# A change to a kernel

A Trainium2 kernel in Tile. Each change is traced through the code before it is run; then its result is given, and at the end why.

## The inputs

From the reference program:

~~~python
D_MODEL = 1024
BATCH = 1
SEQ = 2048
DEPTH = 1
D_MIX = D_MODEL
CONV_CH = D_MIX // 2
CONV_WIDTH = 31
FOX_HEADS = 8
FOX_HEAD_DIM = 64
FOX_WIDTH = FOX_HEADS * FOX_HEAD_DIM
Q_BLOCK = 128
N_MEM = 256
MEM_HEADS = 4
MEM_HEAD_DIM = 128
MEM_INNER = MEM_HEADS * MEM_HEAD_DIM
D_FF = 4 * D_MODEL
EPS = 1e-6
NEG_INF = -1e30
IN_COLS = 2 * CONV_CH + 3 * FOX_WIDTH + FOX_HEADS
kernel_name = "hymba_conformer_fox_sandwich_memory"
_drawn_inputs = setup_inputs
def setup_inputs(seed: int = 0) -> dict:
    key = jax.random.key(seed)
    ks = jax.random.split(key, 24)
    nrm = lambda k, shape, fan_in: jax.random.normal(k, shape, jnp.float32) * (fan_in ** -0.5)
    gain = lambda k, shape: 1.0 + 0.05 * jax.random.normal(k, shape, jnp.float32)
    small = lambda k, shape: 0.02 * jax.random.normal(k, shape, jnp.float32)
    L = DEPTH
    return {
        "x": jax.random.normal(ks[0], (BATCH, SEQ, D_MODEL), jnp.float32),
        "mem": jax.random.normal(ks[1], (BATCH, N_MEM, D_MODEL), jnp.float32),
        "norm_mix_pre": gain(ks[2], (L, D_MODEL)),
        "norm_mix_post": gain(ks[3], (L, D_MODEL)),
        "w_in": nrm(ks[4], (L, D_MODEL, IN_COLS), D_MODEL),
        "b_forget": jax.random.uniform(ks[5], (L, FOX_HEADS), jnp.float32, 1.0, 5.0),
        "conv_w": nrm(ks[6], (L, CONV_WIDTH, CONV_CH), CONV_WIDTH),
        "conv_b": small(ks[7], (L, CONV_CH)),
        "conv_ln_g": gain(ks[8], (L, CONV_CH)),
        "conv_ln_b": small(ks[9], (L, CONV_CH)),
        "w_out": nrm(ks[10], (L, D_MIX, D_MODEL), D_MIX),
        "norm_mem_pre": gain(ks[11], (L, D_MODEL)),
        "norm_mem_post": gain(ks[12], (L, D_MODEL)),
        "norm_memkv": gain(ks[13], (L, D_MODEL)),
        "w_mq": nrm(ks[14], (L, D_MODEL, MEM_INNER), D_MODEL),
        "w_mk": nrm(ks[15], (L, D_MODEL, MEM_INNER), D_MODEL),
        "w_mv": nrm(ks[16], (L, D_MODEL, MEM_INNER), D_MODEL),
        "w_mo": nrm(ks[17], (L, MEM_INNER, D_MODEL), MEM_INNER),
        "norm_mlp_pre": gain(ks[18], (L, D_MODEL)),
        "norm_mlp_post": gain(ks[19], (L, D_MODEL)),
        "w_up": nrm(ks[20], (L, D_MODEL, D_FF), D_MODEL),
        "w_down": nrm(ks[21], (L, D_FF, D_MODEL), D_FF),
    }
def setup_inputs(seed=0):
    import zlib
    import numpy as np
    out = dict(_drawn_inputs(seed))
    spreads = {}
    factors = {'conv_ln_b': 4.148}
    for name, (base, spread) in spreads.items():
        noise = np.random.default_rng([zlib.crc32(name.encode()), seed]).standard_normal(out[name].shape)
        drawn = base * np.exp(spread * noise) if base else spread * noise
        out[name] = __import__('jax').numpy.asarray(drawn.astype(out[name].dtype))
    for name, factor in factors.items():
        out[name] = (out[name] * factor).astype(out[name].dtype)
    return out
~~~

## The kernel

This version passes the check below. Parts that the changes do not touch are left out, as marked.

~~~python
from contextlib import ExitStack
import numpy as np
import concourse.bass as bass
import concourse.tile as tile
from concourse import mybir
from concourse._compat import with_exitstack
from concourse.masks import make_identity
F32 = mybir.dt.float32
F32R = mybir.dt.float32r
AF = mybir.ActivationFunctionType
ALU = mybir.AluOpType
AX = mybir.AxisListType
PSUM = bass.MemoryType.PSUM
DRAM = bass.MemoryType.DRAM
P = 128
S = 2048
D = 1024
KT = D // P
TC = 512
NCH = S // TC
HALF = 1024
NH = 8
DH = 64
CONV = 31
PAD = CONV - 1
CCH = 512
NMEM = 256
MH = 4
DFF = 4096
EPS = 1e-6
NEG = -1e30
QB = 256
BUFS = {
    "wr": 2, "wh": 2, "wl": 2, "xh": 1, "xl": 1,
    "mk": 6, "bk": 7, "vk": 1,
    "mu": 5, "bu": 2, "bp": 2,
    "ms": 4, "bs": 3, "vs": 3,
    "mm": 2, "sc": 2, "pt": 2, "o": 1, "stat": 1,
}
MAIN = dict(k="mk", u="mu", u2="mu", s="ms", ps="mm", tp="mm", pv="mm", w=("wh", "wl"))
SIDE = dict(k="bk", u="bu", u2="bp", s="bs", ps="sc", tp="pt", pv="o", w=("xh", "xl"))
class Trunk:
    def __init__(self, ctx, tc, ins, out):
        self.tc = tc
        self.nc = tc.nc
        self.i = ins
        self.out = out
        self.n = 0
        pool = lambda name, **kw: ctx.enter_context(tc.tile_pool(name=name, bufs=1, **kw))
        self.cpool = pool("const")
        self.sb = pool("sb")
        self.pp = pool("ps", space=PSUM)
        self.dr = pool("dr", space=DRAM)
    def _t(self, pool, shape, dt, tag, bufs, name):
        self.n += 1
        return pool.tile(shape, dt, name=f"{name}_{self.n}", tag=tag, bufs=bufs)
    def tile(self, tag, shape, dt=F32, name="t"):
        return self._t(self.sb, shape, dt, tag, BUFS[tag], name)
    def ps(self, tag, shape=(P, TC)):
        return self._t(self.pp, list(shape), F32, tag, BUFS[tag], tag)
    def st(self, shape, dt=F32, name="st"):
        return self._t(self.sb, shape, dt, "st", 16, name)
    def dram(self, shape, dt=F32, name="d"):
        self.n += 1
        return self.dr.tile(shape, dt, name=f"{name}_{self.n}", tag=f"{name}_{self.n}")
    def load(self, dst, src):
        self.nc.gpsimd.dma_start(dst, src)
    def store(self, dst, src):
        self.nc.sync.dma_start(dst, src)
    def add(self, out, a, b):
        self.nc.vector.tensor_tensor(out=out, in0=a, in1=b, op=ALU.add)
    def mul(self, out, a, b):
        self.nc.vector.tensor_tensor(out=out, in0=a, in1=b, op=ALU.mult)
    def split(self, hi, lo, x):
        self.nc.scalar.copy(hi, x)
        self.nc.vector.tensor_tensor(out=lo, in0=x, in1=hi.bitcast(F32), op=ALU.subtract)
    def scaled_split(self, hi, lo, x, s):
        self.nc.scalar.activation(hi, x, AF.Copy, scale=s)
        self.nc.vector.scalar_tensor_tensor(
            out=lo, in0=x, scalar=s, in1=hi.bitcast(F32), op0=ALU.mult, op1=ALU.subtract)
    def weight(self, src, shape, into=None, g=MAIN):
        raw = self.tile("wr", [P] + shape, F32, "wr")
        self.nc.sync.dma_start(raw, src)
        if into is None:
            hi, lo = [self.tile(t, [P] + shape, F32R, t) for t in g["w"]]
        else:
            hi, lo = into
        self.split(hi, lo, raw)
        return hi, lo
    def wtiles(self, src, g=MAIN):
        wh, wl = self.weight(src, [KT, P], g=g)
        return [(wh[:, k], wl[:, k]) for k in range(KT)]
    def mm3(self, ps, lhs, rhs, first=True, last=True):
        mm = self.nc.tensor.matmul
        n = len(lhs)
        for j, ((ah, al), (bh, bl)) in enumerate(zip(lhs, rhs)):
            mm(ps, ah, bh, start=first and j == 0, stop=False)
            mm(ps, ah, bl, start=False, stop=False)
            mm(ps, al, bh, start=False, stop=last and j == n - 1)
    def square_sum(self, ss, x, first, tag):
        if first:
            self.nc.scalar.activation(ss, x, AF.Square)
        else:
            sq = self.tile(tag, list(x.shape), name="sq")
            self.nc.scalar.activation(sq, x, AF.Square)
            self.add(ss, ss, sq)
    def token_mean(self, ss, ones, w=TC):
        ps = self.ps("stat")
        n = w // P
        for t in range(n):
            self.nc.tensor.matmul(ps[:, t : t + 1], ss[:, t * P : (t + 1) * P], ones[:, 0:1],
                                  start=True, stop=True)
        return ps[:, :n]
    def token_rstd(self, ss, ones, w=TC):
        m = self.token_mean(ss, ones, w)
        r = self.st([P, w // P], name="rstd")
        self.nc.scalar.activation(r, m, AF.Sqrt, bias=self.eps, scale=1.0)
        self.nc.vector.reciprocal(r, r)
        return r
    def spread(self, r, tag):
        n = r.shape[1]
        dg = self.tile(tag, [P, n, P], name="diag")
        self.mul(dg, self.ident.unsqueeze(1).to_broadcast([P, n, P]), r.unsqueeze(2).to_broadcast([P, n, P]))
        ps = self.ps("stat")
        self.nc.tensor.matmul(ps[:, : n * P], self.ones, dg.rearrange("p n q -> p (n q)"), start=True, stop=True)
        return ps[:, : n * P]
    @staticmethod
    def ktiles(hl):
        his, los = hl
        return [(his[k // 4][:, k % 4], los[k // 4][:, k % 4]) for k in range(KT)]
    def pair8(self, w, name, tags):
        ts = [self.tile(tag, [P, 4, w], F32R, name) for tag in tags]
        return ts[0::2], ts[1::2]
    def setup(self):
        nc, i = self.nc, self.i
        ct = lambda shape, name, dt=F32: self.cpool.tile(shape, dt, name=name)
        self.ident = ct([P, P], "ident")
        make_identity(nc, self.ident)
        self.ones = ct([P, P], "ones")
        nc.vector.memset(self.ones, 1.0)
        self.onesD = ct([P, 1], "onesD")
        nc.vector.memset(self.onesD, 1.0 / D)
        self.onesC = ct([P, P], "onesC")
        nc.vector.memset(self.onesC, 1.0 / CCH)
        self.eps = ct([P, 1], "eps")
        nc.vector.memset(self.eps, EPS)
        self.g = ct([P, 7, KT], "gains")
        self.cw = ct([P, 4, CONV], "convw")
        self.cvec = ct([P, 3, 4], "cvec")
        self.bf = ct([NH, 1], "bf")
        self.wf = ct([P, KT, 64], "wf", F32R)
        self.carry = ct([NH, 1], "carry")
        self.rs = {c: ct([P, NH, 4], f"rs{c}") for c in range(NCH)}
        self.d_u = [self.dram([P, PAD + S], name="du") for _ in range(4)]
        self.d_cu = [self.dram([P, 4, TC], name="dcu") for _ in range(NCH)]
        self.d_att = [[self.dram([P, TC], name="datt") for _ in range(NCH)] for _ in range(4)]
        self.d_k = [[self.dram([2, 2, DH, HALF], name="dk") for _ in range(2)] for _ in range(4)]
        self.d_q = [[self.dram([2, 2, DH, TC], name="dq") for _ in range(NCH)] for _ in range(4)]
        self.d_v = [self.dram([NH, P, 8, P], name="dv") for _ in range(2)]
        self.d_nc = [self.dram([NH, HALF], name="dnc") for _ in range(2)]
        self.d_rs = [self.dram([NH, TC], name="drs") for _ in range(NCH)]
        self.d_mk = self.dram([P, MH, 2, NMEM], name="dmk")
        self.d_mv = self.dram([P, 2, 2, MH * P], name="dmv")
        self.d_x1 = [self.dram([P, KT, TC], name="dx1") for _ in range(NCH)]
        self.d_x2 = [self.dram([P, KT, TC], name="dx2") for _ in range(NCH)]
    def setup_late(self):
        nc, i = self.nc, self.i
        self.load(self.cw, i["conv_w"])
        self.load(self.cvec, i["cvec"])
        self.load(self.bf, i["b_forget"])
        nc.vector.memset(self.wf.bitcast(F32), 0.0)
        raw = self.tile("vs", [P, KT, NH], name="wfraw")
        self.load(raw, i["w_f"])
        nc.scalar.copy(self.wf[:, :, 0:NH], raw)
        nc.vector.tensor_tensor(out=self.wf[:, :, 32 : 32 + NH], in0=raw,
                                in1=self.wf[:, :, 0:NH].bitcast(F32), op=ALU.subtract)
        z = self.st([P, PAD], name="zpad")
        nc.vector.memset(z, 0.0)
        for t in range(4):
            self.store(self.d_u[t][:, :PAD], z)
    def mem_load(self):
        m = [self.tile("bu", [P, 4, NMEM], name="mem") for _ in range(2)]
        for b in range(2):
            self.nc.sync.dma_start(m[b], self.i["mem"][4 * b : 4 * b + 4].rearrange("k p t -> p k t"))
        return m
    def x_load(self, c, dma, tag):
        xs = []
        for b in range(2):
            t = self.tile(tag, [P, 4, TC], name="x")
            dma(t, self.i["x"][4 * b : 4 * b + 4, :, c * TC : (c + 1) * TC].rearrange("k p t -> p k t"))
            xs.append(t)
        return xs
    def normed(self, out, xs, g, w, tags, stag="ms"):
        nc = self.nc
        ss = self.tile(stag, [P, w], name="nss")
        for k in range(KT):
            self.square_sum(ss, xs[k // 4][:, k % 4], k == 0, stag)
        yield 4
        r = self.spread(self.token_rstd(ss, self.onesD, w), stag)
        yield 1
        hl = self.pair8(w, "h", tags)
        for k in range(KT):
            x = xs[k // 4][:, k % 4]
            nc.vector.scalar_tensor_tensor(out=x, in0=x, scalar=g[:, k : k + 1], in1=r,
                                           op0=ALU.mult, op1=ALU.mult)
            if k % 2:
                sl = slice(k % 4 - 1, k % 4 + 1)
                self.split(hl[0][k // 4][:, sl], hl[1][k // 4][:, sl], xs[k // 4][:, sl])
                yield 2.4
        out.extend(self.ktiles(hl))
    def mem_stage(self, mt):
        nc, i = self.nc, self.i
        mk = self.tile("bk", [P, MH, 2, NMEM], F32R, name="mk")
# ... lines 214 to 220 left out
        mv = self.tile("bk", [P, 2, 2, MH * P], F32R, name="mv")
        pss = [self.ps("sc") for _ in range(2)]
# ... lines 223 to 232 left out
    def mix_in(self, h, ht, late=None):
# ... lines 234 to 239 left out
        for b in range(2):
            wv = []
            for q in range(2):
                wv.append([self.tile("mu", [P, 4, 256], F32R, name="wv") for _ in range(2)])
                self.weight(i["w_v"][b, q], [4, 256], wv[q])
            wk = [(wv[k // 4][0][:, k % 4], wv[k // 4][1][:, k % 4]) for k in range(KT)]
            for t in range(8):
# ... lines 247 to 249 left out
                v = self.tile("ms", [P, 4, 2, DH], F32R, name="v")
# ... lines 251 to 256 left out
    def glu(self, h, t, ht, late):
# ... lines 258 to 260 left out
        for j in range(2):
# ... lines 262 to 266 left out
            sig = self.tile("ms", [P, TC], name="sig")
# ... lines 268 to 284 left out
    def qk(self, h, t, ht):
        nc, i = self.nc, self.i
        for base in (12, 8):
            w = self.wtiles(i["w_in"][base + t])
            for j in range(2):
                ps = self.ps("mm")
                self.mm3(ps, w, ht[j])
                o = self.tile("mu", [P, 2, TC], F32R, name="qk")
# ... lines 293 to 298 left out
    def conv_push(self, c, t):
        nc = self.nc
        box = {}
        def begin():
            if t == 0:
                self.acc = self.tile("vk", [P, 4, TC], name="acc")
            box["u"] = u = self.tile("vs", [P, PAD + TC], name="cu")
            self.load(u, self.d_u[t][:, c * TC : (c + 1) * TC + PAD])
            nc.vector.tensor_scalar(
                out=self.acc[:, t], in0=u[:, 0:TC], scalar1=self.cw[:, t, 0:1],
                scalar2=self.cvec[:, 0, t : t + 1], op0=ALU.mult, op1=ALU.add)
        def tap(w):
            a = self.acc[:, t]
            nc.vector.scalar_tensor_tensor(
                out=a, in0=box["u"][:, w : w + TC], scalar=self.cw[:, t, w : w + 1], in1=a,
                op0=ALU.mult, op1=ALU.add)
# ... lines 315 to 319 left out
    def conv_norm(self, c):
        nc = self.nc
        acc = self.acc
        box = {}
        def mean():
            tot = self.tile("vs", [P, TC], name="tot")
            t2 = self.tile("vs", [P, TC], name="tot2")
            self.add(tot, acc[:, 0], acc[:, 1])
            self.add(t2, acc[:, 2], acc[:, 3])
            self.add(tot, tot, t2)
            box["mu"] = self.ps("stat")
            nc.tensor.matmul(box["mu"], self.onesC, tot, start=True, stop=True)
        def center(t):
            if t == 0:
                box["ss"] = self.tile("vs", [P, TC], name="lss")
            a = acc[:, t]
            nc.vector.tensor_tensor(out=a, in0=a, in1=box["mu"], op=ALU.subtract)
            self.square_sum(box["ss"], a, t == 0, "vs")
            if t == 3:
                box["r"] = self.token_rstd(box["ss"], self.onesC)
        def finish(t):
            if t == 0:
                box["r"] = self.spread(box["r"], "vs")
            a = acc[:, t]
            self.mul(a, a, box["r"])
            nc.scalar.activation(a, a, AF.Silu, bias=self.cvec[:, 2, t : t + 1],
                                 scale=self.cvec[:, 1, t : t + 1])
            if t == 3:
                self.store(self.d_cu[c], acc)
        self.bg.insert(0, (c, 1.8, mean))
        for t in range(4):
            self.bg.insert(1 + t, (c, 1.2, lambda t=t: center(t)))
        for t in range(4):
            self.bg.insert(5 + t, (c, 0.9, lambda t=t: finish(t)))
    def gate(self, h, ht):
        nc = self.nc
        W = HALF
        z, e, u, ln = [self.tile("mu", [NH, W], name="gate") for _ in range(4)]
# ... lines 358 to 369 left out
        nc.scalar.activation(e, e, AF.Exp, scale=-1.0)
# ... lines 371 to 384 left out
    def attend(self, chunks):
        nc = self.nc
        L = TC * (chunks[-1] + 1)
        small = L <= HALF
        pend = None
        for hd in range(NH):
            t, e = hd // 2, hd % 2
            if small:
                kv = self.tile("bk", [P, 2, L], F32R, name="kv")
                ks, v = kv[:, 0], kv[:, 1].rearrange("p (t d) -> p t d", d=P)
            else:
                ks = self.tile("bk", [P, L], F32R, name="ks")
                v = self.tile("bk", [P, L // P, P], F32R, name="vv")
            bias = self.tile("bk", [P, L], name="bias")
            for g in range((L + HALF - 1) // HALF):
                w = min(HALF, L - g * HALF)
                sl = slice(g * HALF, g * HALF + w)
                self.load(ks[:, sl], self.d_k[t][g][e, :, :, :w].rearrange("l d t -> (l d) t"))
                self.load(bias[:, sl], self.d_nc[g][hd : hd + 1, :w].to_broadcast([P, w]))
                self.load(v[:, 8 * g : 8 * g + w // P], self.d_v[g][hd, :, : w // P])
            for c in chunks:
                q = self.tile("bu", [P, 2, TC], F32R, name="q")
                for l in range(2):
                    for r in range(2):
                        self.load(q[r * DH : (r + 1) * DH, l], self.d_q[t][c][e, l])
                for b in range(TC // QB):
                    rows = []
                    sc = self.scores(c, hd, b, ks, bias, q, small, rows)
                    pv = self.values(*pend) if pend is not None else iter(())
                    for cost in sc:
                        yield cost
                        cost = next(sc, None)
                        if cost is not None:
                            yield cost
# ... lines 419 to 424 left out
        for c in chunks:
            flat = self.rs[c].rearrange("p a b -> p (a b)")
            nc.vector.reciprocal(flat, flat)
            ps = self.ps("stat")
            nc.tensor.transpose(ps[:32, :P], flat, self.ident)
            rt = self.tile("bs", [32, P], name="rt")
            nc.scalar.copy(rt, ps[:32, :P])
            self.store(self.d_rs[c].rearrange("a (b c) -> (a b) c", c=P), rt)
    def scores(self, c, hd, b, ks, bias, q, small, rows):
        nc = self.nc
        L = c * TC + (b + 1) * QB
        dg = self.tile("bs", [P, 2, QB], name="dg")
        nc.gpsimd.affine_select(
            out=dg, in_=bias[:, L - QB : L].unsqueeze(1).to_broadcast([P, 2, QB]),
            pattern=[[P, 2], [-1, QB]], compare_op=ALU.is_ge, fill=NEG, base=0, channel_multiplier=1)
        if small:
            pr = self.tile("bk", [P, 2, HALF], name="prow")
            rows += [pr[:, 0, :L], pr[:, 1, :L]]
        else:
            rows += [self.tile("bk", [P, L], name="prow") for _ in range(2)]
        mx = self.st([P, 2, 9], name="mx")
        for t in range(2):
            p = rows[t]
            qs = slice(b * QB + t * P, b * QB + (t + 1) * P)
            n = 0
            for k0 in range(0, L, TC):
                w = min(TC, L - k0)
                ps = self.ps("sc")
                nc.tensor.matmul(ps[:, :w], q[:, 0, qs], ks[:, k0 : k0 + w], start=True, stop=False)
                nc.tensor.matmul(ps[:, :w], q[:, 1, qs], ks[:, k0 : k0 + w], start=False, stop=True)
                d0 = max(L - QB, k0)
                parts = []
                if min(d0, k0 + w) > k0:
                    parts.append((k0, min(d0, k0 + w), bias[:, k0 : min(d0, k0 + w)]))
                if k0 + w == L:
                    parts.append((d0, L, dg[:, t]))
                for (a, z, bi) in parts:
                    nc.vector.tensor_tensor_reduce(
                        out=p[:, a:z], in0=ps[:, a - k0 : z - k0], in1=bi, op0=ALU.add, op1=ALU.max,
                        scale=1.0, scalar=-3e38, accum_out=mx[:, t, n : n + 1])
                    n += 1
                if k0 + w == L:
                    nm = mx[:, t, 8:9]
                    nc.vector.tensor_reduce(nm, mx[:, t, :n], axis=AX.X, op=ALU.max, negate=True)
                    nc.scalar.activation(p, p, AF.Exp, bias=nm, scale=1.0,
                                         accum_out=self.rs[c][:, hd, 2 * b + t : 2 * b + t + 1])
                yield 0.43 * w / TC
    def values(self, c, hd, b, prow, v):
        nc = self.nc
        L = c * TC + (b + 1) * QB
        e = hd % 2
        nk = L // P
        o = self.ps("o")[:, :QB]
        prev = None
        for k0 in range(0, nk + 2, 2):
            cur = None
            if k0 < nk:
# ... lines 482 to 486 left out
                pp = self.tile("bp", [P, 2, 2, QB], F32R, name="pp")
# ... lines 488 to 498 left out
        tmp = self.tile("bs", [P, QB], name="otmp")
        mine, other = slice(e * DH, (e + 1) * DH), slice((1 - e) * DH, (2 - e) * DH)
        nc.scalar.copy(tmp[mine], o[other])
        self.add(tmp[mine], o[mine], tmp[mine])
        self.store(self.d_att[hd // 2][c][mine, b * QB : (b + 1) * QB], tmp[mine])
    def take_y(self, ps, ys, f, g, ss, tag):
        self.nc.scalar.activation(ys[f // 4][:, f % 4], ps, AF.Copy, scale=g[:, f : f + 1])
        self.square_sum(ss, ps, f == 0, tag)
    def residual(self, g, ys, ss, xsrc, dst):
        r = self.token_rstd(ss, self.onesD)
        yield 1.5
        r = self.spread(r, g["s"])
        yield 1
        for k in range(KT):
            y = ys[k // 4][:, k % 4]
            x = self.tile(g["s"], [P, TC], name="xr")
            self.load(x, xsrc(k))
            self.mul(y, y, r)
            self.add(y, y, x)
            if k % 4 == 3:
                self.store(dst[:, k - 3 : k + 1], ys[k // 4])
            yield 1.2
    def mix_out(self, c, g):
        nc, i = self.nc, self.i
        hl = self.pair8(TC, "cat", [g["k"]] * 4)
        cu = self.tile(g["k"], [P, 4, TC], name="cu")
        self.load(cu, self.d_cu[c])
        self.split(hl[0][0], hl[1][0], cu)
        yield 2.2
        at = self.tile(g["k"], [P, 4, TC], name="at")
        for t in range(4):
            self.load(at[:, t], self.d_att[t][c])
            rb = self.tile(g["s"], [P, TC], name="rb")
            for e in range(2):
                self.load(rb[e * DH : (e + 1) * DH],
                          self.d_rs[c][2 * t + e : 2 * t + e + 1].to_broadcast([DH, TC]))
            self.mul(at[:, t], at[:, t], rb)
            if t % 2:
                sl = slice(t - 1, t + 1)
                self.split(hl[0][1][:, sl], hl[1][1][:, sl], at[:, sl])
                yield 2.4
        kt = self.ktiles(hl)
        ys = [self.tile(g["k"], [P, 4, TC], name="y") for _ in range(2)]
        ss = self.tile(g["s"], [P, TC], name="ss")
        for f in range(KT):
            w = self.wtiles(i["w_out"][f], g)
            ps = self.ps(g["ps"])
            self.mm3(ps, w, kt)
            self.take_y(ps, ys, f, self.g[:, 1], ss, g["s"])
            yield 5.2
        yield from self.residual(g, ys, ss, lambda k: i["x"][k, :, c * TC : (c + 1) * TC], self.d_x1[c])
        h2 = self.pair8(TC, "h2", [g["k"]] * 4)
        s2 = self.tile(g["s"], [P, TC], name="s2s")
        for k in range(KT):
            x = ys[k // 4][:, k % 4]
            self.scaled_split(h2[0][k // 4][:, k % 4], h2[1][k // 4][:, k % 4], x, self.g[:, 2, k : k + 1])
            self.square_sum(s2, x, k == 0, g["s"])
            yield 1.2
        sc = self.token_rstd(s2, self.onesD)
        nc.vector.tensor_scalar(out=sc, in0=sc, scalar1=float(P) ** -0.5, scalar2=None, op0=ALU.mult)
        yield from self.cross(c, h2, sc, g)
    def cross(self, c, h2, sc, g):
        nc, i = self.nc, self.i
        kt = self.ktiles(h2)
        q2 = [self.tile(g["k"], [P, 2, 2, TC], F32R, name="mq") for _ in range(2)]
        for f in range(MH):
            w = self.wtiles(i["w_mq"][f], g)
            ps = self.ps(g["ps"])
# ... lines 567 to 569 left out
        mk = self.tile(g["k"], [P, MH, 2, NMEM], F32R, name="mk2")
        self.load(mk, self.d_mk)
        mv = self.tile(g["k"], [P, 2, 2, MH * P], F32R, name="mv2")
        self.load(mv, self.d_mv)
        o2 = [self.tile(g["k"], [P, 2, 2, TC], F32R, name="mo") for _ in range(2)]
        os = []
        pend = None
        for hd in range(MH + 1):
            if hd < MH:
                q = q2[hd // 2][:, hd % 2]
                p = self.tile(g["u"], [P, 4, NMEM], name="mp")
                rsum = self.st([P, 4], name="rsum")
                for a in range(2):
                    ps = self.ps(g["ps"])
# ... lines 584 to 602 left out
            if pend is not None:
                pp, ph = pend
                pts = []
                for m in range(2):
# ... lines 607 to 609 left out
                    pt = self.tile(g["u2"], [P, 2, TC], F32R, name="mpt")
# ... lines 611 to 616 left out
                o = o2[ph // 2][:, ph % 2]
                self.split(o[:, 0], o[:, 1], ps)
                os.append((o[:, 0], o[:, 1]))
                yield 1.5
            if hd < MH:
                pend = (p, hd)
        ys = [self.tile(g["k"], [P, 4, TC], name="y2") for _ in range(2)]
        ss = self.tile(g["s"], [P, TC], name="ss2")
        for f2 in range(4):
            wh, wl = self.weight(i["w_mo"][f2], [2, MH, P], g=g)
            for e in range(2):
                f = 2 * f2 + e
                ps = self.ps(g["ps"])
                self.mm3(ps, [(wh[:, e, k], wl[:, e, k]) for k in range(MH)], os)
                self.take_y(ps, ys, f, self.g[:, 4], ss, g["s"])
                yield 2.6
        yield from self.residual(g, ys, ss, lambda k: self.d_x1[c][:, k], self.d_x2[c])
        self.x2[c] = ys
    def mlp_prep(self, c):
        nc = self.nc
        xs = self.x2.pop(c)
        hl = self.pair8(TC, "h3", ["mk"] * 4)
        ss = self.tile("ms", [P, TC], name="ss3")
        for k in range(KT):
            x = xs[k // 4][:, k % 4]
            self.scaled_split(hl[0][k // 4][:, k % 4], hl[1][k // 4][:, k % 4], x, self.g[:, 5, k : k + 1])
            self.square_sum(ss, x, k == 0, "ms")
            yield 1.3
        m = self.token_mean(ss, self.onesD)
        r4 = self.st([P, 4], name="r2")
        nc.vector.tensor_scalar(out=r4, in0=m, scalar1=EPS, scalar2=None, op0=ALU.add)
        nc.vector.reciprocal(r4, r4)
        self.h3[c] = (self.ktiles(hl), r4)
    def mlp(self, c, before=(), ahead=()):
        nc, i = self.nc, self.i
        before, ahead = iter(before), iter(ahead)
        ht, r4 = self.h3.pop(c)
        ys = [self.tile("mk", [P, 4, TC], name="yacc") for _ in range(2)]
        ssy = r2 = None
        def up(f):
            hid = self.tile("mu", [P, 2, TC], F32R, name="hid")
            w = self.wtiles(i["w_up"][f])
            ps = self.ps("mm")
            self.mm3(ps, w, ht)
            r = self.tile("ms", [P, TC], name="relu")
            nc.scalar.activation(r, ps, AF.Relu)
            self.mul(r, r, r)
            self.split(hid[:, 0], hid[:, 1], r)
            return hid[:, 0], hid[:, 1]
        nb = DFF // 512
        hids = []
        for f in range(5):
            hids.append(up(f))
            next(before, None)
            next(before, None)
            yield 5.2
        for _ in before:
            pass
        for blk in range(nb):
            cur, hids = hids[:4], hids[4:]
            if blk == nb - 1:
                r2 = self.tile("ms", [P, TC], name="r2b")
                nc.scalar.copy(r2, self.spread(r4, "ms"))
                ssy = self.tile("ms", [P, TC], name="ssy")
            for o2 in range(4):
                wh, wl = self.weight(i["w_down"][blk, o2], [2, 4, P])
                for e in range(2):
                    o = 2 * o2 + e
                    ps = self.ps("mm")
                    self.mm3(ps, [(wh[:, e, k], wl[:, e, k]) for k in range(4)], cur)
                    y = ys[o // 4][:, o % 4]
                    if blk == 0:
                        nc.scalar.copy(y, ps)
                    else:
                        self.add(y, ps, y)
                    if blk == nb - 1:
                        self.mul(y, y, r2)
                        self.square_sum(ssy, y, o == 0, "ms")
                if blk == nb - 1:
                    for _ in range(3):
                        next(ahead, None)
                yield 5.2
            for f in range(4 * blk + 5, min(4 * blk + 9, DFF // P)):
                hids.append(up(f))
                yield 5.2
        for _ in ahead:
            pass
        self.fin[c] = (ys, ssy)
    def mlp_out(self, c):
        nc = self.nc
        ys, ssy = self.fin.pop(c)
        r = self.spread(self.token_rstd(ssy, self.onesD), "ms")
        yield 1
        for f in range(KT):
            x2 = self.tile("ms", [P, TC], name="x2r")
            self.load(x2, self.d_x2[c][:, f])
            y = ys[f // 4][:, f % 4]
            nc.vector.scalar_tensor_tensor(out=y, in0=y, scalar=self.g[:, 6, f : f + 1], in1=r,
                                           op0=ALU.mult, op1=ALU.mult)
            self.add(y, y, x2)
            if f % 2:
                self.store(self.out[f - 1 : f + 1, :, c * TC : (c + 1) * TC].rearrange("k p t -> p k t"),
                           ys[f // 4][:, f % 4 - 1 : f % 4 + 1])
            yield 1
    def conv_flush(self, c):
        while self.bg and self.bg[0][0] <= c:
            self.bg.pop(0)[2]()
    def drive(self, main, side=(), ratio=1.0, bg=0.0, drain=True):
        side = iter(side)
        tm = ts = tb = 0.0
        for c in main:
            tm += c
            while ts < tm * ratio:
                s = next(side, None)
                if s is None:
                    break
                ts += s
            while self.bg and tb < (tm + ts) * bg:
                _, cost, fn = self.bg.pop(0)
                fn()
                tb += cost
        print("drive", round(tm), round(ts), len(self.bg))
        for s in side if drain else ():
            if s is None:
                break
            ts += s
            while self.bg and tb < (tm + ts) * bg:
                _, cost, fn = self.bg.pop(0)
                fn()
                tb += cost
        print("  drained", round(ts), len(self.bg))
    def run(self):
        nc = self.nc
        self.bg = []
        self.setup()
        self.h3, self.x2, self.fin = {}, {}, {}
        nc.sync.dma_start(self.g, self.i["gains"])
        xs = self.x_load(0, nc.sync.dma_start, "mk")
        mt, h = [], [[] for _ in range(NCH)]
        def chain(*gs):
            for g in gs:
                yield from g
        def norm(c, xs=None):
            if xs is None:
                xs = self.x_load(c, self.load, "bk")
            yield from self.normed(h[c], xs, self.g[:, 0], TC,
                                   ["mk"] * 4 if c % 2 == 0 else ["mk", "mk", "bk", "bk"])
        def mixer(c, g):
            self.conv_flush(c)
            yield from self.mix_out(c, g)
        def memory():
            m = self.mem_load()
            yield from self.normed(mt, m, self.g[:, 3], NMEM, ["mu"] * 4, "bs")
        self.drive(norm(0, xs))
        self.setup_late()
        n1 = norm(1)
        n2 = chain(norm(2), norm(3))
        self.drive(self.mix_in(0, h[:2], n1), bg=0.42)
        self.drive(memory())
        self.drive(self.mem_stage(mt), n2, ratio=1.0)
        self.drive(self.mix_in(1, h[2:]), self.attend([0, 1]), ratio=0.4, bg=0.3)
        done = set()
        def tail():
            yield from self.attend([2])
            for c in (1, 2, 3):
                if c > 1:
                    yield from self.attend([3]) if c == 2 else ()
                yield from mixer(c, SIDE)
                done.add(c)
                while c in self.x2:
                    yield None
        side = tail()
        def prep(c):
            while c not in done:
                next(side)
            yield from self.mlp_prep(c)
        self.drive(mixer(0, MAIN), side, ratio=0.3, bg=0.05, drain=False)
        self.drive(self.mlp_prep(0))
        self.drive(self.mlp(0, (), prep(1)), side, ratio=0.8, bg=0.2, drain=False)
        self.drive(self.mlp(1, self.mlp_out(0), prep(2)), side, ratio=0.98, bg=0.2, drain=False)
        self.drive(self.mlp(2, self.mlp_out(1), prep(3)), side, ratio=0.55, bg=0.2)
        self.drive(self.mlp(3, self.mlp_out(2)))
        self.drive(self.mlp_out(3))
@with_exitstack
def trunk_kernel(ctx: ExitStack, tc: tile.TileContext, *args):
    ins = dict(zip(_NAMES, args))
    Trunk(ctx, tc, ins, args[len(_NAMES)]).run()
_NAMES = ["x", "mem", "gains", "w_in", "w_v", "w_f", "b_forget", "conv_w", "cvec", "w_out",
          "w_mq", "w_mk", "w_mv", "w_mo", "w_up", "w_down"]
def _layout(a):
    tr = lambda w, *s: np.asarray(w)
    f = {n: np.asarray(v)[0] for n, v in a.items()}
    def cols(w):
        k, n = w.shape
        return w.reshape(k // P, P, n // P, P).transpose(2, 1, 0, 3)
    def vec(v):
        return v.reshape(-1, P).T
    L = {}
# ... lines 815 to 834 left out
def kernel(**inputs):
# ... lines 836 to 839 left out
    for name, a in _layout(inputs).items():
        arrays[f"in_{name}_dram"] = a
        args.append(nc.dram_tensor(f"in_{name}_dram", a.shape, mybir.dt.from_np(a.dtype), kind="ExternalInput").ap())
    args.append(nc.dram_tensor("out_0_dram", (KT, P, S), F32, kind="ExternalOutput").ap())
# ... lines 844 to 849 left out
~~~

## The check

Each version is built for the chip and then run in the instruction-level simulator with its race detector on. The run must end, and the outputs must be finite and agree with the reference within bounds. A version can fail by a data race, a semaphore race, a deadlock, NaN or inf, wrong values, a read of memory that it has not written, or a refusal by the build. The simulator fills memory that was never written with NaN and refuses most reads of bytes that still belong to an earlier tile. Tile gives a tile its slot at its first write; tiles of one tag take their slots in the order in which the code first writes them, while other ready work may be reordered; a deadlock over slots is found when the kernel is built.

## Change 1, to the kernel above

~~~diff
--- before.py
+++ after.py
@@ -34,11 +34,12 @@
     "wr": 2, "wh": 2, "wl": 2, "xh": 1, "xl": 1,
     "mk": 6, "bk": 7, "vk": 1,
     "mu": 5, "bu": 2, "bp": 2,
-    "ms": 4, "bs": 3, "vs": 3,
+    "ms": 4, "bs": 3, "vs": 3, "row": 3,
     "mm": 2, "sc": 2, "pt": 2, "o": 1, "stat": 1,
 }
 MAIN = dict(k="mk", u="mu", u2="mu", s="ms", ps="mm", tp="mm", pv="mm", w=("wh", "wl"))
 SIDE = dict(k="bk", u="bu", u2="bp", s="bs", ps="sc", tp="pt", pv="o", w=("xh", "xl"))
+LOG = lambda *a: None
 class Trunk:
     def __init__(self, ctx, tc, ins, out):
         self.tc = tc
@@ -104,25 +105,33 @@
             sq = self.tile(tag, list(x.shape), name="sq")
             self.nc.scalar.activation(sq, x, AF.Square)
             self.add(ss, ss, sq)
-    def token_mean(self, ss, ones, w=TC):
+    def token_rstd(self, ss, scale):
+        ps = self.ps("stat")
+        for t in range(4):
+            self.nc.tensor.matmul(ps[:, t : t + 1], ss[:, t * P : (t + 1) * P], self.sel[0][:, 0, 0:1],
+                                  start=True, stop=True)
+        r = self.st([P, 4], name="rstd")
+        self.nc.scalar.activation(r, ps[:, :4], AF.Sqrt, bias=self.eps, scale=1.0)
+        self.nc.vector.reciprocal(r, r)
+        return r
+    def row_mean(self, ss, sel, w=TC):
         ps = self.ps("stat")
         n = w // P
         for t in range(n):
-            self.nc.tensor.matmul(ps[:, t : t + 1], ss[:, t * P : (t + 1) * P], ones[:, 0:1],
-                                  start=True, stop=True)
-        return ps[:, :n]
-    def token_rstd(self, ss, ones, w=TC):
-        m = self.token_mean(ss, ones, w)
-        r = self.st([P, w // P], name="rstd")
-        self.nc.scalar.activation(r, m, AF.Sqrt, bias=self.eps, scale=1.0)
+            self.nc.tensor.matmul(ps[:n, :P], sel[:, t, :n], ss[:, t * P : (t + 1) * P],
+                                  start=t == 0, stop=t == n - 1)
+        return ps[:n, :P]
+    def row_rstd(self, ss, sel, w=TC):
+        r = self.tile("row", [4, P], name="row")[: w // P]
+        self.nc.scalar.activation(r, self.row_mean(ss, sel, w), AF.Sqrt, bias=self.eps[: w // P], scale=1.0)
         self.nc.vector.reciprocal(r, r)
         return r
-    def spread(self, r, tag):
-        n = r.shape[1]
-        dg = self.tile(tag, [P, n, P], name="diag")
-        self.mul(dg, self.ident.unsqueeze(1).to_broadcast([P, n, P]), r.unsqueeze(2).to_broadcast([P, n, P]))
+    def spread(self, r):
+        n = r.shape[0]
         ps = self.ps("stat")
-        self.nc.tensor.matmul(ps[:, : n * P], self.ones, dg.rearrange("p n q -> p (n q)"), start=True, stop=True)
+        for t in range(n):
+            self.nc.tensor.matmul(ps[:, t * P : (t + 1) * P], self.ident[:n, t : t + 1].to_broadcast([n, P]), r,
+                                  start=True, stop=True)
         return ps[:, : n * P]
     @staticmethod
     def ktiles(hl):
@@ -136,10 +145,15 @@
         ct = lambda shape, name, dt=F32: self.cpool.tile(shape, dt, name=name)
         self.ident = ct([P, P], "ident")
         make_identity(nc, self.ident)
-        self.ones = ct([P, P], "ones")
+        self.ones = ct([P, 1], "ones")
         nc.vector.memset(self.ones, 1.0)
-        self.onesD = ct([P, 1], "onesD")
-        nc.vector.memset(self.onesD, 1.0 / D)
+        self.sel = []
+        for n, v in (("selD", 1.0 / D), ("selC", 1.0 / CCH)):
+            t = ct([P, 4, 4], n)
+            nc.vector.memset(t, 0.0)
+            for j in range(4):
+                nc.vector.memset(t[:, j, j : j + 1], v)
+            self.sel.append(t)
         self.onesC = ct([P, P], "onesC")
         nc.vector.memset(self.onesC, 1.0 / CCH)
         self.eps = ct([P, 1], "eps")
@@ -153,7 +167,7 @@
         self.rs = {c: ct([P, NH, 4], f"rs{c}") for c in range(NCH)}
         self.d_u = [self.dram([P, PAD + S], name="du") for _ in range(4)]
         self.d_cu = [self.dram([P, 4, TC], name="dcu") for _ in range(NCH)]
-        self.d_att = [[self.dram([P, TC], name="datt") for _ in range(NCH)] for _ in range(4)]
+        self.d_att = [self.dram([4, P, TC], name="datt") for _ in range(NCH)]
         self.d_k = [[self.dram([2, 2, DH, HALF], name="dk") for _ in range(2)] for _ in range(4)]
         self.d_q = [[self.dram([2, 2, DH, TC], name="dq") for _ in range(NCH)] for _ in range(4)]
         self.d_v = [self.dram([NH, P, 8, P], name="dv") for _ in range(2)]
@@ -174,7 +188,7 @@
         nc.scalar.copy(self.wf[:, :, 0:NH], raw)
         nc.vector.tensor_tensor(out=self.wf[:, :, 32 : 32 + NH], in0=raw,
                                 in1=self.wf[:, :, 0:NH].bitcast(F32), op=ALU.subtract)
-        z = self.st([P, PAD], name="zpad")
+        z = self.tile("vs", [P, PAD], name="zpad")
         nc.vector.memset(z, 0.0)
         for t in range(4):
             self.store(self.d_u[t][:, :PAD], z)
@@ -196,7 +210,7 @@
         for k in range(KT):
             self.square_sum(ss, xs[k // 4][:, k % 4], k == 0, stag)
         yield 4
-        r = self.spread(self.token_rstd(ss, self.onesD, w), stag)
+        r = self.spread(self.row_rstd(ss, self.sel[0], w))
         yield 1
         hl = self.pair8(w, "h", tags)
         for k in range(KT):
@@ -336,10 +350,10 @@
             nc.vector.tensor_tensor(out=a, in0=a, in1=box["mu"], op=ALU.subtract)
             self.square_sum(box["ss"], a, t == 0, "vs")
             if t == 3:
-                box["r"] = self.token_rstd(box["ss"], self.onesC)
+                box["r"] = self.row_rstd(box["ss"], self.sel[1])
         def finish(t):
             if t == 0:
-                box["r"] = self.spread(box["r"], "vs")
+                box["r"] = self.spread(box["r"])
             a = acc[:, t]
             self.mul(a, a, box["r"])
             nc.scalar.activation(a, a, AF.Silu, bias=self.cvec[:, 2, t : t + 1],
@@ -404,9 +418,8 @@
                 self.load(v[:, 8 * g : 8 * g + w // P], self.d_v[g][hd, :, : w // P])
             for c in chunks:
                 q = self.tile("bu", [P, 2, TC], F32R, name="q")
-                for l in range(2):
-                    for r in range(2):
-                        self.load(q[r * DH : (r + 1) * DH, l], self.d_q[t][c][e, l])
+                for r in range(2):
+                    self.load(q[r * DH : (r + 1) * DH], self.d_q[t][c][e].rearrange("l d t -> d l t"))
                 for b in range(TC // QB):
                     rows = []
                     sc = self.scores(c, hd, b, ks, bias, q, small, rows)
@@ -442,7 +455,7 @@
             rows += [pr[:, 0, :L], pr[:, 1, :L]]
         else:
             rows += [self.tile("bk", [P, L], name="prow") for _ in range(2)]
-        mx = self.st([P, 2, 9], name="mx")
+        mx = self.st([P, 2, 8], name="mx")
         for t in range(2):
             p = rows[t]
             qs = slice(b * QB + t * P, b * QB + (t + 1) * P)
@@ -464,7 +477,7 @@
                         scale=1.0, scalar=-3e38, accum_out=mx[:, t, n : n + 1])
                     n += 1
                 if k0 + w == L:
-                    nm = mx[:, t, 8:9]
+                    nm = mx[:, t, 7:8]
                     nc.vector.tensor_reduce(nm, mx[:, t, :n], axis=AX.X, op=ALU.max, negate=True)
                     nc.scalar.activation(p, p, AF.Exp, bias=nm, scale=1.0,
                                          accum_out=self.rs[c][:, hd, 2 * b + t : 2 * b + t + 1])
@@ -500,43 +513,39 @@
         mine, other = slice(e * DH, (e + 1) * DH), slice((1 - e) * DH, (2 - e) * DH)
         nc.scalar.copy(tmp[mine], o[other])
         self.add(tmp[mine], o[mine], tmp[mine])
-        self.store(self.d_att[hd // 2][c][mine, b * QB : (b + 1) * QB], tmp[mine])
+        self.store(self.d_att[c][hd // 2, mine, b * QB : (b + 1) * QB], tmp[mine])
     def take_y(self, ps, ys, f, g, ss, tag):
         self.nc.scalar.activation(ys[f // 4][:, f % 4], ps, AF.Copy, scale=g[:, f : f + 1])
         self.square_sum(ss, ps, f == 0, tag)
-    def residual(self, g, ys, ss, xsrc, dst):
-        r = self.token_rstd(ss, self.onesD)
+    def residual(self, ys, ss, xs, dst):
+        r = self.row_rstd(ss, self.sel[0])
         yield 1.5
-        r = self.spread(r, g["s"])
+        r = self.spread(r)
         yield 1
         for k in range(KT):
             y = ys[k // 4][:, k % 4]
-            x = self.tile(g["s"], [P, TC], name="xr")
-            self.load(x, xsrc(k))
             self.mul(y, y, r)
-            self.add(y, y, x)
+            self.add(y, y, xs[k // 4][:, k % 4])
             if k % 4 == 3:
                 self.store(dst[:, k - 3 : k + 1], ys[k // 4])
             yield 1.2
     def mix_out(self, c, g):
         nc, i = self.nc, self.i
-        hl = self.pair8(TC, "cat", [g["k"]] * 4)
         cu = self.tile(g["k"], [P, 4, TC], name="cu")
         self.load(cu, self.d_cu[c])
-        self.split(hl[0][0], hl[1][0], cu)
-        yield 2.2
         at = self.tile(g["k"], [P, 4, TC], name="at")
-        for t in range(4):
-            self.load(at[:, t], self.d_att[t][c])
-            rb = self.tile(g["s"], [P, TC], name="rb")
-            for e in range(2):
-                self.load(rb[e * DH : (e + 1) * DH],
-                          self.d_rs[c][2 * t + e : 2 * t + e + 1].to_broadcast([DH, TC]))
-            self.mul(at[:, t], at[:, t], rb)
-            if t % 2:
-                sl = slice(t - 1, t + 1)
-                self.split(hl[0][1][:, sl], hl[1][1][:, sl], at[:, sl])
-                yield 2.4
+        self.load(at, self.d_att[c].rearrange("t p n -> p t n"))
+        rb = self.tile(g["k"], [P, 4, TC], name="rb")
+        for e in range(2):
+            self.load(rb[e * DH : (e + 1) * DH],
+                      self.d_rs[c].rearrange("(t e) n -> e t n", e=2)[e : e + 1].to_broadcast([DH, 4, TC]))
+        yield 1
+        hl = self.pair8(TC, "cat", [g["k"]] * 4)
+        for b in range(2):
+            if b == 1:
+                self.mul(at, at, rb)
+            self.split(hl[0][b], hl[1][b], (cu, at)[b])
+            yield 2.3
         kt = self.ktiles(hl)
         ys = [self.tile(g["k"], [P, 4, TC], name="y") for _ in range(2)]
         ss = self.tile(g["s"], [P, TC], name="ss")
@@ -546,7 +555,8 @@
             self.mm3(ps, w, kt)
             self.take_y(ps, ys, f, self.g[:, 1], ss, g["s"])
             yield 5.2
-        yield from self.residual(g, ys, ss, lambda k: i["x"][k, :, c * TC : (c + 1) * TC], self.d_x1[c])
+        xs = self.x_load(c, self.load, g["k"])
+        yield from self.residual(ys, ss, xs, self.d_x1[c])
         h2 = self.pair8(TC, "h2", [g["k"]] * 4)
         s2 = self.tile(g["s"], [P, TC], name="s2s")
         for k in range(KT):
@@ -554,7 +564,7 @@
             self.scaled_split(h2[0][k // 4][:, k % 4], h2[1][k // 4][:, k % 4], x, self.g[:, 2, k : k + 1])
             self.square_sum(s2, x, k == 0, g["s"])
             yield 1.2
-        sc = self.token_rstd(s2, self.onesD)
+        sc = self.token_rstd(s2, self.sel[0])
         nc.vector.tensor_scalar(out=sc, in0=sc, scalar1=float(P) ** -0.5, scalar2=None, op0=ALU.mult)
         yield from self.cross(c, h2, sc, g)
     def cross(self, c, h2, sc, g):
@@ -622,6 +632,9 @@
                 pend = (p, hd)
         ys = [self.tile(g["k"], [P, 4, TC], name="y2") for _ in range(2)]
         ss = self.tile(g["s"], [P, TC], name="ss2")
+        xs = [self.tile(g["k"], [P, 4, TC], name="x1") for _ in range(2)]
+        for b in range(2):
+            self.load(xs[b], self.d_x1[c][:, 4 * b : 4 * b + 4])
         for f2 in range(4):
             wh, wl = self.weight(i["w_mo"][f2], [2, MH, P], g=g)
             for e in range(2):
@@ -630,7 +643,7 @@
                 self.mm3(ps, [(wh[:, e, k], wl[:, e, k]) for k in range(MH)], os)
                 self.take_y(ps, ys, f, self.g[:, 4], ss, g["s"])
                 yield 2.6
-        yield from self.residual(g, ys, ss, lambda k: self.d_x1[c][:, k], self.d_x2[c])
+        yield from self.residual(ys, ss, xs, self.d_x2[c])
         self.x2[c] = ys
     def mlp_prep(self, c):
         nc = self.nc
@@ -642,9 +655,8 @@
             self.scaled_split(hl[0][k // 4][:, k % 4], hl[1][k // 4][:, k % 4], x, self.g[:, 5, k : k + 1])
             self.square_sum(ss, x, k == 0, "ms")
             yield 1.3
-        m = self.token_mean(ss, self.onesD)
-        r4 = self.st([P, 4], name="r2")
-        nc.vector.tensor_scalar(out=r4, in0=m, scalar1=EPS, scalar2=None, op0=ALU.add)
+        r4 = self.tile("row", [4, P], name="r2")
+        nc.vector.tensor_scalar(out=r4, in0=self.row_mean(ss, self.sel[0]), scalar1=EPS, scalar2=None, op0=ALU.add)
         nc.vector.reciprocal(r4, r4)
         self.h3[c] = (self.ktiles(hl), r4)
     def mlp(self, c, before=(), ahead=()):
@@ -676,7 +688,7 @@
             cur, hids = hids[:4], hids[4:]
             if blk == nb - 1:
                 r2 = self.tile("ms", [P, TC], name="r2b")
-                nc.scalar.copy(r2, self.spread(r4, "ms"))
+                nc.scalar.copy(r2, self.spread(r4))
                 ssy = self.tile("ms", [P, TC], name="ssy")
             for o2 in range(4):
                 wh, wl = self.weight(i["w_down"][blk, o2], [2, 4, P])
@@ -705,15 +717,20 @@
     def mlp_out(self, c):
         nc = self.nc
         ys, ssy = self.fin.pop(c)
-        r = self.spread(self.token_rstd(ssy, self.onesD), "ms")
+        r = self.spread(self.row_rstd(ssy, self.sel[0]))
         yield 1
+        xs = []
+        def fetch(f):
+            xs.append(self.tile("ms", [P, TC], name="x2r"))
+            self.load(xs[f], self.d_x2[c][:, f])
+        fetch(0)
         for f in range(KT):
-            x2 = self.tile("ms", [P, TC], name="x2r")
-            self.load(x2, self.d_x2[c][:, f])
+            if f + 1 < KT:
+                fetch(f + 1)
             y = ys[f // 4][:, f % 4]
             nc.vector.scalar_tensor_tensor(out=y, in0=y, scalar=self.g[:, 6, f : f + 1], in1=r,
                                            op0=ALU.mult, op1=ALU.mult)
-            self.add(y, y, x2)
+            self.add(y, y, xs[f])
             if f % 2:
                 self.store(self.out[f - 1 : f + 1, :, c * TC : (c + 1) * TC].rearrange("k p t -> p k t"),
                            ys[f // 4][:, f % 4 - 1 : f % 4 + 1])
@@ -735,7 +752,7 @@
                 _, cost, fn = self.bg.pop(0)
                 fn()
                 tb += cost
-        print("drive", round(tm), round(ts), len(self.bg))
+        LOG("drive", round(tm), round(ts), len(self.bg))
         for s in side if drain else ():
             if s is None:
                 break
@@ -744,7 +761,7 @@
                 _, cost, fn = self.bg.pop(0)
                 fn()
                 tb += cost
-        print("  drained", round(ts), len(self.bg))
+        LOG("  drained", round(ts), len(self.bg))
     def run(self):
         nc = self.nc
         self.bg = []
@@ -790,7 +807,7 @@
             while c not in done:
                 next(side)
             yield from self.mlp_prep(c)
-        self.drive(mixer(0, MAIN), side, ratio=0.3, bg=0.05, drain=False)
+        self.drive(mixer(0, MAIN), side, ratio=0.6, bg=0.05, drain=False)
         self.drive(self.mlp_prep(0))
         self.drive(self.mlp(0, (), prep(1)), side, ratio=0.8, bg=0.2, drain=False)
         self.drive(self.mlp(1, self.mlp_out(0), prep(2)), side, ratio=0.98, bg=0.2, drain=False)
~~~

### Trace

1. Hunks in order.
- BUFS gains "row": 3; LOG is a no-op.
- token_rstd now reads `self.sel[0][:, 0, 0:1]`; new row_mean, row_rstd, and spread by `ident` broadcast, all on PSUM tag "stat" (1 slot).
- setup: `ones` shrinks to [P,1], onesD goes, sel tiles [P,4,4] arrive.
- d_att becomes [4,P,TC] per chunk; zpad moves from "st" to "vs".
- normed and conv_norm use row_rstd.
- attend: q loads merged; scores: mx 9→8 columns, nm at 7:8; values: new d_att index.
- residual takes xs tiles; mix_out loads cu, at, rb whole in tag g["k"] ("mk" 6 slots, "bk" 7).
- cross: two x1 tiles in g["k"]; mlp_prep: r4 in "row"; mlp_out prefetches in "ms".
- Ratio of mixer(0) goes 0.3→0.6.

2. row_mean. lhsT `sel[:, t, :n]` is [128,n] with 1/D in column t only; rhs `ss[:, t*P:(t+1)*P]`. Trip t adds the means of tokens t·128.. to row t and zero to the others; `start=t == 0` opens one group over four trips. For w=NMEM, n=2, and `sel[:, 1, :2]` has v at column 1. The memsets in setup write sel before any use. `sel[0][:, 0, 0:1]` is 1/D on all partitions, equal to the old onesD. `eps[:n]` starts at partition 0 like r. The values are right.

3. spread. lhsT is `ident[:n, t:t+1]` broadcast to [n,128], so out[m,j] = r[t,j] for every m, in columns t·128... Each matmul has start and stop, nothing accumulates, and the Trainium skill page "PSUM — Partial Sum Buffer" states that first_mm clears bits, not data, so earlier blocks survive. Is a zero step on the stationary operand legal? The Trainium skill page "TensorE: Matmul & The Clock Gate" lists a column-step range that includes 0 for fast weight load only; for fp32 the Trainium skill does not say. This stays an open build risk. `ones` as [P,1]: any remaining user sits in gate or cross, left out.

4. mx. Largest L = 2048: k0 = 0, 512, 1024 give one part each; k0 = 1536 has d0 = 1792, two parts; n = 5. Columns 0..4 are read and column 7 is written, with no overlap.

5. DMA layouts. q[r·64.., l, :] gets d_q[e, l, d, :], as before. rb[e·64.., t] gets d_rs row 2t+e, matching the old `2*t+e`. at[p,t,:] is d_att[c][t,p,:], written by values for all hd, b: 8 heads × 2 blocks cover it.

6. "mk" in mix_out for mixer(0, MAIN), 6 slots. The h tiles were last read in mix_in(1), so the tag empties. First writes: cu, at, rb (3), hi0, lo0 (5); lo0's subtract ends cu. `self.mul(at, at, rb)` ends rb. hi1, lo1 fit, and at dies. hl (4) + ys (2) = 6. x_load comes after the last mm3, which frees hl: ys+xs = 4. h2 hi/lo b=0 make 6, or wait for residual to free xs; b=1 takes the xs slots. No cycle here.

7. "mk" in cross. h2 (4) + q2 (2) = 6, once ys is dead after s2. h2 dies after the w_mq matmuls; q2, mk, mv, o2 = 6. The reads of q2, mk, mv lie partly in left-out lines, but all precede `ys`. What the printed lines fix: `os` views both o2 tiles, and every trip runs `self.mm3(ps, [...], os)` over all four heads, so both o2 live until f=7's matmuls. First-write order: xs[0], xs[1] (loads before the loop), ys[0] at f=0, ys[1] at f=4. Total o2 2 + xs 2 + ys 2 = 6, exactly the slots. h3 (4) follows as o2 and xs die. MAIN closes at 6 of 6.

8. "bk" for SIDE, 7 slots. tail runs attend([2]), mixer(1), attend([3]), mixer(2), mixer(3) in sequence, so mixer tiles and attend tiles overlap only through x2. x2[c] (2 bk tiles) is read by mlp_prep; `while c in self.x2: yield None` holds tracing until the pop. mixer(c+1) then starts while ys is still being read by prep: cu, at, rb, hi0, lo0 + 2 = 7. If mix_out advances before prep finishes, hi1 waits for cu, which lo0 frees. Is it advanced? `prep` runs through `next(ahead)` inside the main generator, and `for _ in ahead` drains it in the same mlp; side steps interleave. Worst case for c=3 after prep(2): x2 2 + hl 4 + ys[0] = 7; ys[1] waits on prep's reads, which need "mk" slots, not "bk". In mlp's last block "mk" holds ht 4 (dead after up(31)) + ys 2, so h3 fits. The wait resolves. The same 2+4+2 pattern existed before.

9. "row", 3 slots. Long-lived holders: r4 from mlp_prep(c) until spread in blk 7 of mlp(c); conv's box["r"] from center(3) to finish(0); residual's r across `yield 1.5`. During mlp(c): r4 + side residual r + conv r = 3. mlp_out's row_rstd is traced in the first `next(before)`, and a side r may be open then, making a fourth if conv r is open too. At the start of a drive, side may be parked from the earlier drive (`drain=False`). All three at once needs an unlucky parking; possible, not shown. r4(c) is read before prep(c+1) writes r4(c+1).

10. "stat", 1 slot. In residual, r = spread lives across eight yields, as before. Tracing of other stat users inside that window matters: a later stat tile waits for residual's last `self.mul(y, y, r)`. With the new ratio 0.6, side in mixer(0) advances further. Later stat tiles wait on main's residual, which needs only ys, xs and r, all already holding slots. No cycle follows from printed lines. Conversely conv's mu/r on stat across bg items need only "vs".

11. "ms" in mlp_out, 4 slots, traced as `before` of mlp(c+1). ssy dies at row_mean. Trip f holds xs[f], xs[f+1] (2). up's relu tile is short-lived (3). For mlp(3, mlp_out(2)) likewise. prep's ss3 and sq, r2b died in the prior mlp. 3 ≤ 4.

12. Space per partition. "row" adds 3×512 B = 1536 B. "st" shrinks: old max zpad 120 B (mx 72 B), new max mx 64 B, unless left-out lines hold larger; with padding 128→64 saves 16×64 = 1024 B. `ones` saves about 500 B; sel adds 128 B. Net near zero, which explains the mx and zpad moves. rb, xs are 8 KiB, within the existing k slot size.

13. Weighing. No printed line gives wrong values, an unwritten read or a certain slot cycle. Ranked possible faults: a slot deadlock from changed interleaving ("row", "stat", "bk" under ratio 0.6), then refusal of the broadcast lhsT in spread. The riskiest new access is the x1 load in cross, closed by the count o2+xs+ys = 6 against `"mk": 6`. The forecast is a pass.

Verdict before the run: it passes the check (chance of passing: 62 in 100).

### Result

The version deadlocked.

~~~text
DeadlockException: Deadlock detected!
Tile y_3162_18099 (needed by I-18270, InstActivation from kernel.py::518) is waiting for a slot of tag 'bk' of pool 'sb' (bufs=7); all of that tag's slots are held by cat_3157_18089, cat_3158_18090, cat_3159_18091, cat_3160_18092, y2_2971_16968, y2_2972_16969, y_3161_18098.
Tile xh_3199_18346 (needed by I-18348, InstTensorCopy from kernel.py::76) is waiting for a slot of tag 'xh' of pool 'sb' (bufs=1); all of that tag's slots are held by xh_3194_18311.
Tile sc_3196_18315 (needed by I-18316, InstMatmult from kernel.py::98) is waiting for a slot of tag 'sc' of pool 'ps' (bufs=2); all of that tag's slots are held by sc_3186_18245, sc_3191_18280.
Tile wr_3228_18501 (needed by I-18502, InstDMACopy from kernel.py::84) is waiting for a slot of tag 'wr' of pool 'sb' (bufs=2); all of that tag's slots are held by wr_3198_18344, wr_3224_18468.
If the tiles on a line above must be live at the same time, raise bufs= for their tag or give some of them another tag.
  line 861, in kernel: with tile.TileContext(nc) as tc:
~~~

## Trying a fix

On the 'bk' line, cat_3157 to cat_3160, y_3161 and both y2 tiles fill seven slots; `take_y` needs y_3162. The numbering fits mixer(3) over mixer(2)'s `y2`, with sc_3186 and sc_3191 as f=4 and f=5. Without ys[1], 'sc' and then 'xh' stall, wr_3198 keeps its raw weight, and wr_3228 waits. `xs = self.x2.pop(c)` opens the tail's gate before `mlp_prep`'s first read. The side, owed steps while it yielded None, then traces w_out and w_mq in one burst. The reads that free `y2` are traced later, and their "ms" tiles queue behind main work that needs 'wr'. Ratio 0.6 likely set it off by parking the side early. A repair can keep the gate shut until all eight reads are traced; doing so in `mlp_prep` covers every chunk.

~~~diff
--- before.py
+++ after.py
@@ -648,5 +648,5 @@
     def mlp_prep(self, c):
         nc = self.nc
-        xs = self.x2.pop(c)
+        xs = self.x2[c]
         hl = self.pair8(TC, "h3", ["mk"] * 4)
         ss = self.tile("ms", [P, TC], name="ss3")
@@ -656,4 +656,5 @@
             self.square_sum(ss, x, k == 0, "ms")
             yield 1.3
+        del self.x2[c]
         r4 = self.tile("row", [4, P], name="r2")
         nc.vector.tensor_scalar(out=r4, in0=self.row_mean(ss, self.sel[0]), scalar1=EPS, scalar2=None, op0=ALU.add)
~~~

Every read of `y2` is now traced before the next mixer or attend allocates, so y_3162 waits only on earlier work that needs no later 'wr' tile. In `mlp_prep`, "mk" holds two yacc and four h3 tiles, 6 of 6. No tile is added. The side still catches up in a burst, only later, and may park inside `residual`; a second cycle over "stat", "row" or 'wr' could then show beside `mlp_out`. That leaves a real but smaller risk. Chance of passing: 70 in 100.

The patched version passed the check.

The run confirms that holding the gate until all eight reads are traced removes the deadlock, and that no second cycle over "stat", "row" or 'wr' stops this build. It does not show that ratio 0.6 set the fault off; the patched version was not run on a chip. The patch cures the fault and keeps all of change 1. It gives up the tracing of the next mixer or `attend` between prep's steps. Reading wr_3228 as the second w_mq load takes it that the left-out lines of the first loop of `cross` allocate no tile; the reading of sc_3186 and sc_3191 needs only printed lines.

## Why change 1 failed

Tiles of one tag are first written in code order, as the check states. A holder whose last read is traced late can therefore wait, through that reader's other tags, on work traced before that read. A gate on reusing its slots avoids this wait if it opens once the last read is traced; opened earlier, it is safe only where the remaining reads need nothing that queues behind the new user's blocked work. The early pop also stands in the passing kernel, where likely only pacing protected it: the side's yields before the first y totalled 2.2+2.4+2.4 = 7.0, now 1+2.3+2.3 = 5.6, beside the higher ratio.

On a chip. The build stops while the instructions are being ordered, so no program exists and nothing reaches a chip.

The trace in hindsight. Step 8 counted the exact holders, "x2 2 + hl 4 + ys[0] = 7; ys[1] waits on prep's reads", then closed with "The wait resolves. The same 2+4+2 pattern existed before." It assumed that prep depends only on free "mk" slots. Unchecked: prep's square_sum takes "ms" tiles in code order among mlp's, mlp's own squares need w_down loads through the shared "wr", and prep's nine steps are spread over three o2 trips with side steps between. Step 8 saw that mixer(c+1) starts "while ys is still being read by prep", but not that the pop stands before every read in mlp_prep, so that most of those reads are still untraced then. Following `if s is None: break` in drive would have shown that a parked side can trace far ahead at once when the guard opens. Step 8's "h3 fits" was right: mlp_out's reads of the previous chunk's yacc are all traced before blk 0. Step 13 named "bk" last in its list of possible deadlocks, left "wr" out of it, and called the x1 load in cross the riskiest new access. The broadcast lhsT and the "row" count of steps 3 and 9 stand unchanged in the patched version, which passed.

To carry over. When a change alters how generators interleave, by shorter yields or a higher drive ratio for example, and the live tiles of a tag can outnumber its bufs, check whether the guard that holds the next user opens at the last read of the held tiles or at the first step of their reader, and follow that reader's other tags.
